# A change to a kernel

A Trainium2 kernel in raw Bass. Each change is traced through the code before it is run; then its result is given, and at the end why.

## The inputs

From the reference program:

~~~python
D_MODEL = 1024
BATCH = 1
SEQ = 512
DEPTH = 1
GRID_W = 64
CTX_LEN = 256
N_ADA = 6
DIFF_HEADS = 8
DIFF_DH = 64
Q_W = 2 * DIFF_HEADS * DIFF_DH
K_W = 2 * DIFF_HEADS * DIFF_DH
V_W = DIFF_HEADS * 2 * DIFF_DH
ATTN_OUT = V_W
Q_BLK = 128
ROPE_BASE = 10000.0
SGU_CHUNK = 128
SGU_GROUPS = 8
SGU_W = 1024
SGU_GROUP_W = SGU_W // SGU_GROUPS
Z_W = 2 * SGU_W
GATE_W = 2 * D_MODEL
IN_W = Q_W + K_W + V_W + Z_W + GATE_W
PEER_HEADS = 8
PEER_N_KEYS = 128
PEER_N_EXPERTS = PEER_N_KEYS * PEER_N_KEYS
PEER_TOPK = 16
PEER_PK_DIM = 128
PEER_Q_DIM = 2 * PEER_PK_DIM
PEER_BLK = 128
RMS_EPS = 1e-6
DEPTH_2 = 2
N_MIXERS = 2
RWKV_HEAD = 64
RWKV_HEADS = D_MODEL // RWKV_HEAD
DECAY_LORA = 64
AAA_LORA = 64
MV_LORA = 32
GATE_LORA = 160
GN_EPS = 64e-5
N_RWKV_BRANCHES = 6
ATT_HEADS = 16
QK_HEAD = 64
V_HEAD = 64
Q_LORA = 256
KV_LORA = 128
IDX_HEADS = 8
IDX_DIM = 64
TOPK_MAX = 256
Q_BLOCK = 128
DSA_IN = Q_LORA + KV_LORA + IDX_DIM + IDX_HEADS
REL_BUCKETS = 32
REL_MAX_DIST = 128
def setup_inputs(seed=0):
    out = dict(first_inputs(seed))
    for name, value in second_inputs(seed + 1).items():
        if name != "x":
            out[name + "_2"] = value
    return out
def setup_inputs(seed=0):
    import zlib
    import numpy as np
    out = dict(_drawn_inputs(seed))
    spreads = {}
    factors = {'g_pre_mix': 4.968,
     'g_post_mix': 6.045,
     'g_post_ffn': 8.0,
     'b_gate': 8.0,
     'lambda_q1': 4.087,
     'lambda_q2': 8.0,
     'lambda_k2': 3.921,
     'subln_g': 7.364,
     'sgu_ln_g': 7.849,
     'sgu_ln_b': 7.892,
     'sgu_b': 7.763,
     'rwkv_w1_2': 5.348,
     'rwkv_w2_2': 5.242,
     'rwkv_a0_2': 5.475,
     'rwkv_k_k_2': 8.0,
     'rwkv_k_a_2': 5.014,
     'rwkv_lnx_g_2': 8.0,
     'rwkv_lnx_b_2': 8.0,
     'dsa_q_norm_g_2': 8.0,
     'dsa_kv_norm_g_2': 8.0,
     'dsa_kidx_g_2': 8.0,
     'dsa_kidx_b_2': 8.0,
     'ffn_conv_b_2': 5.959}
    for name, (base, spread) in spreads.items():
        noise = np.random.default_rng([zlib.crc32(name.encode()), seed]).standard_normal(out[name].shape)
        drawn = base * np.exp(spread * noise) if base else spread * noise
        out[name] = __import__('jax').numpy.asarray(drawn.astype(out[name].dtype))
    for name, factor in factors.items():
        out[name] = (out[name] * factor).astype(out[name].dtype)
    return out
~~~

## The kernel

This version passes the check below. Parts that the changes do not touch are left out, as marked.

~~~python
from contextlib import ExitStack, contextmanager
import numpy as np
import concourse.bass as bass
from concourse import mybir
F32 = mybir.dt.float32
F32R = mybir.dt.float32r
U32 = mybir.dt.uint32
ALU = mybir.AluOpType
ACT = mybir.ActivationFunctionType
AX = mybir.AxisListType
P = 128
D = 1024
T = 512
CTX = 256
KD = D // P
TT = T // P
W = 512
# ... lines 18 to 25 left out
def phase(nc, *names, also=()):
    with ExitStack() as ctx:
        sems = [ctx.enter_context(nc.semaphore(n, num=SEM_BASE + i)) for i, n in enumerate(names)]
        yield sems
        first = min([SEM_BASE, *(sem.num for sem in also)])
        nc.all_engine_barrier(sems_to_clear=range(first, SEM_BASE + len(names)))
def gather_semaphores(nc, ctx, table, slots):
    first = GATHER_BASE[table]
    return [ctx.enter_context(nc.semaphore(f"{table}{n}_rows_loaded", num=first + n)) for n in range(slots)]
# ... lines 35 to 37 left out
    def __call__(self, ins, wait=True):
# ... lines 39 to 44 left out
def tensors(nc, ctx):
    def sb(name, shape, dt=F32):
        return ctx.enter_context(nc.sbuf_tensor(name, shape, dt, allow_name_mangling=True))
    def ps(name, shape, dt=F32):
        return ctx.enter_context(nc.psum_tensor(name, shape, dt, allow_name_mangling=True))
# ... lines 50 to 59 left out
def split_pair(nc, ctx, name, tokens=T):
    sb, _ = tensors(nc, ctx)
    return tuple(sb(f"{name}_{part}", [P, KD, tokens], F32R) for part in ("hi", "lo"))
def split_lo(dve, split, i, acc, hi_done, copied):
    cols = slice(i * P, (i + 1) * P)
    dve.wait_ge(hi_done, i + 1)
    dve.tensor_tensor(split[1][:, :, cols], acc[:, i % 2], split[0][:, :, cols].bitcast(F32), ALU.subtract).then_inc(copied, 1)
def diff_attention(nc, d, split, kept, kept_loaded):
# ... lines 68 to 71 left out
    with phase(nc, "small_loaded", "turned", "turn_copied",
# ... lines 73 to 79 left out
        sb, ps = tensors(nc, ctx)
        q, k, ident = kept
# ... lines 82 to 110 left out
            def _(sp):
                sp.dma_start(lam4[:], d["lambda4"].to_broadcast([P, 4 * DH])).then_inc(small_loaded, 16)
                sp.dma_start(gs[:], over_partitions(d["subln_g"])).then_inc(small_loaded, 16)
                sp.dma_start(v[:], d["kv"].rearrange("(t p) n -> p t n", p=P)[:, :, D:2 * D]).then_inc(v_loaded, 16)
            @block.gpsimd
            def _(pool):
                steps = Steps(pool, pool_steps)
                steps(pool.memset(mhalf[:], -0.5))
                for i in range(TT):
                    pool.wait_ge(squared, N - TT + i + 1)
                    root_reciprocal(pool, steps, ss[:, i], ss[:, i], 1e-6, mhalf[:]).then_inc(rooted, 1)
# ... lines 122 to 270 left out
def input_products(nc, d, kept, kept_loaded):
# ... lines 272 to 277 left out
    before = [sum(tiles[:b]) for b in range(NB + 1)]
# ... lines 279 to 284 left out
    with phase(nc, "r0_loaded", "r1_loaded", "r2_loaded", "r3_loaded", "r4_loaded", "r5_loaded", "r6_loaded", "r7_loaded",
# ... lines 286 to 302 left out
        sb, ps = tensors(nc, ctx)
# ... lines 304 to 333 left out
        ident = sb("ip_ident", [P, P])
# ... lines 335 to 384 left out
        def cols(b):
# ... lines 386 to 607 left out
            def _(pool):
                steps = Steps(pool, pool_steps)
                steps(pool.memset(mhalf[:], -0.5))
                steps(pool.memset(xhalf[:], -0.5))
                for n, i in enumerate(row_order):
                    pool.wait_ge(squared, n + 1)
                    root_reciprocal(pool, steps, rstd[:, i:i + 1], ss[:, i:i + 1], 1e-6, xhalf[:, i:i + 1]).then_inc(row_rooted, 1)
                for n in range(NB * KD):
                    pool.wait_ge(w_hi, n + 1)
                    pool.tensor_tensor(wl[:, n % RING], raw[:, n % RING], wh[:, n % RING].bitcast(F32),
                                       ALU.subtract).then_inc(w_lo, 1)
                    if n == 5 * KD - 1:
                        for i in range(TT):
                            pool.wait_ge(averaged, i + 1)
                            root_reciprocal(pool, steps, rs[:, i:i + 1], mv[:, i, 1:2], 1e-5, mhalf[:]).then_inc(rooted, 1)
# ... lines 623 to 738 left out
def mix_and_query(nc, d, x):
    CR, QB = 16, 4
    with phase(nc, "a0_loaded", "a1_loaded", "a2_loaded", "a3_loaded", "o0_loaded", "o1_loaded", "c0_loaded", "c1_loaded", "c2_loaded",
# ... lines 742 to 750 left out
        sb, ps = tensors(nc, ctx)
# ... lines 752 to 760 left out
        ident = sb("mq_ident", [P, P])
# ... lines 762 to 1160 left out
    sb, _ = tensors(nc, ctx)
# ... lines 1162 to 1168 left out
def expert_scores(nc, d, x, total, picked, weight, n_loaded, keyed, first):
# ... lines 1170 to 1181 left out
    with phase(nc, "u0_loaded", "u1_loaded", "u2_loaded", "u3_loaded", "u_hi", "u_lo", "h_done", "gelu_done",
# ... lines 1183 to 1194 left out
        sb, ps = tensors(nc, ctx)
        xh, xl = x
        hb = ps("ex_hb", [P, 2, T])
        with ExitStack() as own:
            sb, ps = tensors(nc, own)
# ... lines 1200 to 1221 left out
        with ExitStack() as own:
            sb, ps = tensors(nc, own)
# ... lines 1224 to 1227 left out
        sb, ps = tensors(nc, ctx)
# ... lines 1229 to 1234 left out
        ident = sb("ec_ident", [P, P])
# ... lines 1236 to 1246 left out
        with nc.Block() as block:
# ... lines 1248 to 1500 left out
            def _(dve):
# ... lines 1502 to 1545 left out
                def heads(rows):
# ... lines 1547 to 1634 left out
def expert_sums(nc, d, total, picked, weight, n_loaded, keyed, ready, next_in, next_loaded, rows_stored):
# ... lines 1636 to 1639 left out
    with phase(nc, "e0_loaded", "e1_loaded", "v0_loaded", "v1_loaded", "v_hi", "v_lo", "gated", "act_hi", "act_lo", "key_done",
# ... lines 1641 to 1645 left out
        sb, ps = tensors(nc, ctx)
# ... lines 1647 to 1656 left out
        ident = sb("jn_ident", [P, P])
# ... lines 1658 to 1673 left out
        with nc.Block() as block:
# ... lines 1675 to 1700 left out
            def _(pe):
                def body(at, first, count):
                    for m in range(count):
# ... lines 1704 to 1706 left out
                        for n in range(OB):
                            t, half = divmod(n, HALVES)
                            tok, cols = slice(t * P, (t + 1) * P), slice(half * W, (half + 1) * W)
# ... lines 1710 to 1722 left out
                for t in range(TT - 1):
                    for m in range(BODY - RING, BODY):
# ... lines 1725 to 1728 left out
                        for half in range(HALVES):
                            tok, cols = slice(t * P, (t + 1) * P), slice(half * W, (half + 1) * W)
# ... lines 1731 to 1776 left out
            def _(pool):
                steps = Steps(pool, pool_steps)
                steps(pool.memset(mhalf[:], -0.5))
                for n in range(HK):
                    if n >= RING:
                        pool.wait_ge(summed, n - RING + 2)
                    pool.indirect_dma_start(near[:, n % RING], None, d["peer_v"],
                                            bass.IndirectOffsetOnAxis(ap=picked[:, n:n + 1], axis=0)).then_inc(n_loaded[n % RING], 16)
                for i in range(TT):
                    pool.wait_ge(squared, i + 1)
                    root_reciprocal(pool, steps, st[:, i, 1:2], st[:, i, 0:1], 1e-6, mhalf[:]).then_inc(rooted, 1)
            @block.vector
            def _(dve):
# ... lines 1790 to 1814 left out
                for i in range(TT):
                    dve.wait_ge(rooted, i + 1)
                    dve.wait_ge(row_loaded[i], 16)
                    for u in range(2):
                        cols = slice(u * W, (u + 1) * W)
# ... lines 1820 to 1825 left out
def projected_ffn(nc, d, x, w, n, x_in, x_out, xT_out):
# ... lines 1827 to 1836 left out
    with phase(nc, "p0_loaded", "p1_loaded", "p2_loaded", "p3_loaded", "p_hi", "p_lo", "rows_loaded", "vec_loaded", "tile_done",
# ... lines 1838 to 1846 left out
        sb, ps = tensors(nc, ctx)
# ... lines 1848 to 1851 left out
        ident = sb("pf_ident", [P, P])
# ... lines 1853 to 1891 left out
        def cols(s):
            return slice(s * W, (s + 1) * W)
        with nc.Block() as block:
# ... lines 1895 to 2060 left out
            def _(pool):
                steps = Steps(pool, pool_steps)
                def split(b, u):
                    pool.wait_ge(w_hi, b + 1)
                    pool.tensor_tensor(wl[:, u], raw[:, u], wh[:, u].bitcast(F32), ALU.subtract).then_inc(w_lo, 1)
                def root(j, i, ready, done):
                    pool.wait_ge(ready, i + 1)
                    root_reciprocal(pool, steps, rs[:, j, i:i + 1], mv[:, j, i, 1:2], 1e-5, mhalf[:]).then_inc(done, 1)
                steps(pool.memset(mhalf[:], -0.5))
                split(0, 0)
                split(1, 1)
                for i in range(TT):
                    root(0, i, averaged, rooted)
                with pool.Fori(1, C // 2 + 1) as i:
                    split(i * 2, 0)
                    split(i * 2 + 1, 1)
                for b in range(2, DB):
                    pool.wait_ge(w_hi, C + b + 1)
                    hi, lo = slot(b)
                    pool.tensor_tensor(lo, raw[:, b % 2], hi.bitcast(F32), ALU.subtract).then_inc(w_lo, 1)
                for i in range(TT):
                    root(1, i, averaged2, rooted2)
            @block.vector
            def _(dve):
# ... lines 2085 to 2118 left out
                dve.sem_inc(h_done, 2)
                dve.wait_ge(c_loaded, 32)
                with dve.Fori(0, C // 2) as i:
                    for u in range(2):
# ... lines 2123 to 2135 left out
                        chunk = bass.ds(i * 2 + u, 1)
                        dve.tensor_tensor(hl[:, chunk, :].rearrange("p o t -> p (o t)"), h[:, u],
                                          hh[:, chunk, :].bitcast(F32).rearrange("p o t -> p (o t)"),
                                          ALU.subtract).then_inc(h_lo, 1)
# ... lines 2140 to 2143 left out
RC = 64
NC_ = T // RC
LOG_DECAY = -float(np.exp(-0.5))
def rwkv_inputs(nc, d, given, low_loaded, rows_stored):
    LOW = {3: ((0, 64, 0),), 4: ((64, 64, 1),), 5: ((128, 128, 2), (256, 32, 3))}
    ORDER = (1, 4, 3, 0, 2, 5)
# ... lines 2150 to 2159 stand in the diff
        xm = sb("ri_xm", [P, 3, KD, T])
        mid = sb("ri_mid", [P, 4, T])
        wt = sb("ri_w", [P, 2, 3, KD, P])
# ... lines 2163 to 2168 stand in the diff
        work = sb("ri_work", [P, 32, T])
        dx, xl = work[:, 8:16], work[:, 16:32].rearrange("p (u k) t -> p u k t", u=2)
        a5 = work[:, 0:10].rearrange("p (u n) t -> p u n t", u=2)
        kk, sq, nrm, kn, b, c, cp, rc, t1, t2 = (work[:, n, :] for n in range(10, 20))
        arbk = work[:, 20:28].rearrange("p (u n) t -> p u n t", u=2)
        bonus, gate = work[:, 28:30], work[:, 30:32]
        acc = ps("ri_acc", [P, 6, T])
        two = ps("ri_two", [P, 2, T])
        w_loaded, stored = (w0_loaded, w1_loaded), (stored0, stored1)
        STORES, LOADS = 4, 7
        KS = 11
        with nc.Block() as block:
            @block.sync
            def _(sp):
                def load(i, u):
                    at = bass.ds(i * (2 * P) + u * P, P)
# ... lines 2185 to 2191 left out
                def rows(name, n):
                    return name.rearrange("(q p) t -> p q t", p=P)[:, bass.ds(n, 1), :].rearrange("p o t -> p (o t)")
                def store(i, u):
                    n = i * 2 + u
                    sp.wait_ge(out_ready, n + 1)
                    sp.dma_start(d["arbk"][bass.ds(n, 1)].rearrange("o p c t -> p (o c) t"), arbk[:, u]).then_inc(stored[u], 16)
                    sp.dma_start(rows(d["bonus"], n), bonus[:, u]).then_inc(stored[u], 16)
                    sp.dma_start(rows(d["vg"][0], n), a5[:, u, 2]).then_inc(stored[u], 16)
                    sp.dma_start(rows(d["vg"][1], n), gate[:, u]).then_inc(stored[u], 16)
                load(0, 0)
                load(0, 1)
# ... lines 2203 to 2208 stand in the diff
                        store(i, u)
                        load(i + 1, u)
                for u in range(2):
                    store(KD // 2 - 1, u)
                sp.dma_start(d["pc"], pc[:]).then_inc(pc_stored, 16)
                sp.wait_ge(pc_stored, 16)
# ... lines 2215 to 2218 left out
            def _(pe):
                pe.wait_ge(low_loaded, 64)
                for j, n in enumerate((3, 4, 5)):
                    if j:
                        pe.wait_ge(mixed, KD * (j + 1))
                    for s, (col, rank, slot) in enumerate(LOW[n]):
                        if n == 5:
                            pe.wait_ge(low_ready, s + 1)
                        for k in range(KD):
                            if j == 0:
                                pe.wait_ge(mixed, k + 1)
# ... lines 2230 to 2236 stand in the diff
                    for u in range(2):
                        n = i * 2 + u
                        pe.wait_ge(w_loaded[u], i * (16 * LOADS) + 16 * LOADS)
                        for j, what in enumerate(ORDER):
                            pe.wait_ge(copied, i * 12 + (6 * u + j + 1))
# ... lines 2242 to 2245 left out
                            else:
                                parts = LOW[what]
                                for s, (_, rank, slot) in enumerate(parts):
# ... lines 2249 to 2251 left out
                            if what == 0:
                                pe.wait_ge(squared, n + 1)
                                pe.wait_ge(rooted, n + 1)
                                pe.matmul(two[:, 0, :], ones[:], sq, start=True, stop=True).then_inc(summed, 1)
# ... lines 2256 to 2258 left out
            def _(act):
                act.sem_inc(stored0, 16 * STORES)
                act.sem_inc(stored1, 16 * STORES)
                act.sem_inc(copied, 6)
                act.sem_inc(rooted, 1)
                low_funcs = (ACT.Tanh, ACT.Copy, ACT.Sigmoid, ACT.Sigmoid)
# ... lines 2265 to 2271 stand in the diff
                        n = i * 2 + u
                        q = bass.ds(n, 1)
                        act.wait_ge(slot_used, n + 1)
                        act.wait_ge(stored[u], i * (16 * STORES) + 16 * STORES)
                        for j, what in enumerate(ORDER):
                            act.wait_ge(bank_done, i * 12 + (6 * u + j + 1))
                            if what in (3, 4):
                                out = a5[:, u, what]
                                ins = act.activation(out, acc[:, j, :], ACT.Sigmoid, bias=w0[:, what - 3, q])
# ... lines 2281 to 2284 left out
                            else:
                                ins = act.activation(gate[:, u] if what == 5 else a5[:, u, what], acc[:, j, :], ACT.Copy)
                            ins.then_inc(copied, 1)
                            if what == 1:
                                act.wait_ge(copied, i * 12 + (6 * u + 7))
                                act.activation(sq, a5[:, u, 1], ACT.Square, scale=cols[:, 0, q]).then_inc(squared, 1)
                            if what == 0:
                                act.wait_ge(summed, n + 1)
                                act.wait_ge(nrm_used, n + 1)
                                act.activation(nrm, two[:, 0, :], ACT.Sqrt).then_inc(rooted, 1)
            @block.vector
            def _(dve):
                dve.sem_inc(slot_used, 2)
                dve.sem_inc(nrm_used, 1)
                dve.wait_ge(low_loaded, 64)
                dve.tensor_scalar(dx[:, :, 0:1], x[:, :, 0:1], -1.0, None, ALU.mult).then_inc(mix_steps, 1)
                def difference(k):
                    dve.tensor_tensor(dx[:, k, 1:T], x[:, k, 0:T - 1], x[:, k, 1:T], ALU.subtract).then_inc(mix_steps, 1)
                difference(0)
                for j, what in enumerate((3, 4, 5, 1, 0, 2)):
# ... lines 2305 to 2309 left out
                    for k in range(KD):
                        if j == 0:
                            if k + 1 < KD:
                                difference(k + 1)
# ... lines 2314 to 2320 stand in the diff
                c64 = c.rearrange("p (e t) -> p e t", t=RC)
                dve.memset(cp, 1.0).then_inc(parts_done, 1)
                dve.wait_ge(parts_done, 1)
                with dve.Fori(0, KD // 2) as i:
                    for u in range(2):
                        n = i * 2 + u
                        q = bass.ds(n, 1)
# ... lines 2328 to 2330 left out
                        def step(ins, wait=True):
                            nonlocal steps
                            ins.then_inc(dve_steps, 1)
                            steps += 1
                            if wait:
                                dve.wait_ge(dve_steps, base + steps)
                        def ready(what):
                            dve.wait_ge(copied, i * 12 + (6 * u + AT[what] + 7))
                        dve.wait_ge(stored[u], i * (16 * STORES) + 16 * STORES)
                        ready(1)
                        step(dve.tensor_scalar(kk, k, cols[:, 0, q], None, ALU.mult), wait=False)
# ... lines 2342 to 2349 left out
                        dve.tensor_tensor(t1, r, kn, ALU.mult).then_inc(unit_steps, 1)
                        step(dve.reciprocal(rc, c), wait=False)
                        dve.wait_ge(unit_steps, n * 3 + 1)
                        dve.tensor_scalar(t1, t1, cols[:, 2, q], None, ALU.mult).then_inc(rk_done, 1)
                        step(dve.tensor_copy(cp64[:, :, 1:RC], c64[:, :, 0:RC - 1]), wait=False)
                        step(dve.tensor_copy(pc[:, q, :].rearrange("p o e -> p (o e)"), c64[:, :, RC - 1]))
                        dve.tensor_tensor(arbk[:, u, 1], r, c, ALU.mult).then_inc(parts_done, 1)
                        dve.tensor_tensor(arbk[:, u, 3], kn, rc, ALU.mult).then_inc(parts_done, 1)
                        dve.wait_ge(rooted, n + 2)
                        step(dve.tensor_scalar(nrm, nrm, 1e-12, None, ALU.max))
                        step(dve.reciprocal(nrm, nrm))
                        dve.tensor_tensor(kk, kk, nrm, ALU.mult).then_inc(unit_steps, 1)
                        dve.wait_ge(unit_steps, n * 3 + 2)
                        dve.sem_inc(nrm_used, 1)
                        dve.scalar_tensor_tensor(arbk[:, u, 0], kk, -1.0, cp, ALU.mult, ALU.mult).then_inc(parts_done, 1)
                        dve.tensor_tensor(b, kk, a, ALU.mult).then_inc(unit_steps, 1)
                        dve.wait_ge(unit_steps, n * 3 + 3)
                        dve.tensor_tensor(arbk[:, u, 2], b, rc, ALU.mult).then_inc(parts_done, 1)
                        ready(2)
                        dve.wait_ge(rk_summed, n + 1)
# ... lines 2370 to 2378 stand in the diff
    SLOTS = 4
    with phase(nc, "small_loaded", "slot0_loaded", "slot1_loaded", "slot2_loaded", "slot3_loaded", "ba_done", "ba_masked",
               "ka_done", "ka_masked", "lv_done", "v_copied", "ab_done", "ab_copied", "k_done", "k_copied", "x_steps", "x_ready",
# ... lines 2382 to 2386 left out
            h_ready), ExitStack() as ctx:
        sb, ps = tensors(nc, ctx)
# ... lines 2389 to 2391 left out
        mask2 = sb("rc_mask2", [P, 2, RC])
        lmask = sb("rc_lmask", [P, 2, RC])
        emask = sb("rc_emask", [P, LEVELS, RC])
        eye = sb("rc_eye", [P, RC])
        ba = sb("rc_ba", [P, SLOTS, NC_, 2, RC])
        ka = sb("rc_ka", [P, SLOTS, NC_, 2, RC])
        xx = sb("rc_xx", [P, 2, 2, NC_, RC])
# ... lines 2399 to 2411 left out
        heads = [slice(RC * c, RC * c + RC) for c in range(2)]
# ... lines 2413 to 2419 left out
        with nc.Block() as block:
            @block.sync
            def _(sp):
                src = d["arbk"].rearrange("q p c t -> p q c t")
                v_src = d["vg"][0].rearrange("(q p) t -> p q t", p=P)
                def load(n):
                    s = n % SLOTS
                    sp.dma_start(ar[:, s], src[:, n, 0:2, :]).then_inc(loaded[s], 16)
                    sp.dma_start(bk[:, s], src[:, n, 2:4, :]).then_inc(loaded[s], 16)
                    sp.dma_start(vT[:, s], v_src[:, n, :]).then_inc(loaded[s], 16)
                for n in range(SLOTS):
                    load(n)
                for n in range(SLOTS, KD):
                    sp.wait_ge(r_ready, n - SLOTS + 1)
                    load(n)
# ... lines 2435 to 2688 left out
            def _(pool):
                def level_mask(n, lv):
                    pool.tensor_tensor(em[:, n % 2, lv], ba[:, n % SLOTS, :, 0, :], over(emask[:, lv]),
                                       ALU.mult).then_inc(em_ready, 1)
                def upper(n):
                    pool.tensor_tensor(xx[:, n % 2, 1], ba[:, n % SLOTS, :, 0, :], over(lmask[:, 1]),
                                       ALU.mult).then_inc(xt_steps, 1)
                def upper_eye(n):
                    pool.wait_ge(xt_steps, n + 1)
                    pool.tensor_tensor(xx[:, n % 2, 1], xx[:, n % 2, 1], over(eye[:]), ALU.add).then_inc(xt_ready, 1)
                pool.wait_ge(small_loaded, 80)
                for n in range(0, KD, 2):
                    pool.wait_ge(ba_masked, n + 1)
                    level_mask(n, 0)
                    pool.wait_ge(ba_masked, n + 2)
                    level_mask(n + 1, 0)
                    upper(n)
                    upper(n + 1)
                    upper_eye(n)
                    upper_eye(n + 1)
                    for lv in range(1, LEVELS):
                        level_mask(n, lv)
# ... lines 2711 to 2736 stand in the diff
            return sp_[:, half, 0:HQ * RC].rearrange("p (q t) -> p q t", q=HQ)
        with nc.Block() as block:
            @block.tensor
            def _(pe):
                def next_state(e):
                    for half in range(2):
                        pe.wait_ge(s_ready, 2 * (e - 1) + half + 1)
                        own = slice(half * HQ, (half + 1) * HQ)
                        for h in heads:
                            pe.matmul(state(half)[h], eye[h, :], hs[h, own, e, :], start=True, stop=False)
                        for q in range(HQ):
                            for h in heads:
# ... lines 2749 to 2756 stand in the diff
                        pe.wait_ge(s_ready, 2 * e)
                        if e > 1:
                            pe.wait_ge(y_added, e - 1)
                        for q in range(KD):
                            for h in heads:
                                mm = pe.matmul(yp[h, q, :], s[h, q, :], of(r, e)[h, q], start=True, stop=True)
                        mm.then_inc(y_done, 1)
                    m = e - 1
# ... lines 2765 to 2824 stand in the diff
                    own = slice(half * HQ, (half + 1) * HQ)
                    dve.tensor_tensor(s[:, own], src, pc[:, own, e].unsqueeze(2).to_broadcast([P, HQ, RC]),
                                      ALU.mult).then_inc(s_ready, 1)
                dve.memset(eps[:], 64e-5).then_inc(cleared, 1)
# ... lines 2829 to 2834 stand in the diff
                                dve.wait_ge(y_done, e)
                            dve.wait_ge(s_done, 2 * (e - 1) + half + 1)
                            decayed(e, half, state(half))
# ... lines 2838 to 2857 stand in the diff
                        dve.wait_ge(hi_done, o + 1)
                        dve.tensor_tensor(of(split[1], o), of(y, o), of(split[0], o).bitcast(F32),
                                          ALU.subtract).then_inc(lo_done, 1)
def rwkv_recurrence(nc, d, r, y, split):
    with ExitStack() as ctx:
        sb, _ = tensors(nc, ctx)
        gt = sb("rr_gt", [P, KD, NC_, RC])
        hs = sb("rr_hs", [P, KD, NC_, RC])
        pc = sb("rr_pc", [P, KD, NC_])
# ... lines 2867 to 2875 left out
def sparse_projections(nc, d, o):
    M = 640
    with phase(nc, "bias_loaded", "bias_done", "bias_copied", "bias_stored", "x_loaded", "w_loaded", "vec_loaded", "h_done", "h_copied", "summed", "rooted", "rows_done",
# ... lines 2879 to 2881 left out
        sb, ps = tensors(nc, ctx)
# ... lines 2883 to 2889 left out
        ident = sb("sp_ident", [P, P])
# ... lines 2891 to 2917 left out
            def _(sp):
                sp.dma_start(rb[:], d["rel_bias"]).then_inc(bias_loaded, 16)
                sp.dma_start(hot[:], d["buckets"]).then_inc(bias_loaded, 16)
                sp.dma_start(x[:], d["x4T"].rearrange("(k p) t -> p k t", p=P)).then_inc(x_loaded, 16)
                sp.dma_start(win[:], d["dsa_w_in"].rearrange("(k p) n -> p k n", p=P)).then_inc(x_loaded, 16)
                sp.dma_start(vec[:], over_partitions(d["dsa_vecs"])).then_inc(vec_loaded, 16)
                sp.dma_start(ident[:], d["ident"]).then_inc(vec_loaded, 16)
                sp.dma_start(wuq[:], d["dsa_w_uq"].rearrange("(k p) n -> p k n", p=P)).then_inc(w_loaded, 16)
                sp.dma_start(wqi[:], d["dsa_w_qidx"].rearrange("(k p) n -> p k n", p=P)).then_inc(w_loaded, 16)
                sp.dma_start(wuk[:], d["dsa_w_uk"]).then_inc(w_loaded, 16)
                sp.dma_start(wuv[:], d["dsa_w_uv"]).then_inc(w_loaded, 16)
                sp.wait_ge(bias_copied, 2)
                sp.dma_start(d["fb"], fb[:].unsqueeze(1).to_broadcast([AH, P, M])).then_inc(bias_stored, 16)
                sp.wait_ge(bias_stored, 16)
# ... lines 2932 to 2959 left out
            def _(act):
                for i in range(TT):
                    act.wait_ge(h_done, i + 1)
                    act.activation(h[:, i, :], hp[:, i, 0:DSA_IN], ACT.Copy).then_inc(h_copied, 1)
                for i in range(TT):
                    act.wait_ge(turned, i + 1)
                    act.activation(lat[:, :, i * P:(i + 1) * P], hp[:, i, 0:3 * P].rearrange("p (c t) -> p c t", c=3),
                                   ACT.Copy)
                    act.activation(o["kiT"][:, i * P:(i + 1) * P], hp[:, i, 3 * P:4 * P], ACT.Copy).then_inc(turn_copied, 1)
                for n in range(0, len(outs), 2):
                    act.wait_ge(bank_done, n + 1)
                    act.activation(outs[n][1], op[:, n % 4, :], ACT.Copy, scale=outs[n][2]).then_inc(act_copied, 1)
            @block.gpsimd
            def _(pool):
                steps = Steps(pool, pool_steps)
                steps(pool.memset(mhalf[:], -0.5))
                for i in range(TT):
                    pool.wait_ge(summed, i + 1)
                    steps(root_reciprocal(pool, steps, rt[:, i, 0:2], st[:, i, 0:2], 1e-6, mhalf[:]), wait=False)
                    root_reciprocal(pool, steps, rt[:, i, 2:3], st[:, i, 2:3], 1e-5, mhalf[:, 0:1]).then_inc(rooted, 1)
# ... lines 2980 to 3009 left out
def sparse_attention(nc, d, o, split):
# ... lines 3011 to 3020 left out
    with phase(nc, "bias_loaded", "ident_loaded", "index_done", "relu_done", "scored", "cleared", "causal", "chosen", "masked",
# ... lines 3022 to 3026 left out
        sb, ps = tensors(nc, ctx)
# ... lines 3028 to 3031 left out
        ident = sb("sa_ident", [P, P])
# ... lines 3033 to 3045 left out
            def _(sp):
                sp.dma_start(ident[:], d["ident"]).then_inc(ident_loaded, 16)
                fb = d["fb"]
                diagonals = bass.AP(fb.tensor, P - 1, [[640 - 1, P], [P * 640, AH], [1, T]])
                sp.dma_start(tb[:], diagonals).then_inc(bias_loaded, 16)
            @block.gpsimd
            def _(pool):
                pool.memset(o["am"][:, 0, :], 0.0).then_inc(cleared, 1)
                pool.wait_ge(cleared, 1)
                first = o["am"][:, 0, 0:P]
                pool.affine_select(out=first, in_=first, compare_op=ALU.is_ge, fill=-MASKED, base=0, pattern=[[-1, P]],
                                   channel_multiplier=1).then_inc(cleared, 1)
                for i in tiles:
                    pool.wait_ge(scored, IH * i)
                    last = sc[:, i, i * P:(i + 1) * P]
                    pool.affine_select(out=last, in_=last, compare_op=ALU.is_ge, fill=MASKED, base=0, pattern=[[-1, P]],
                                       channel_multiplier=1).then_inc(causal, 1)
                pool.wait_ge(cleared, 2)
                pool.wait_ge(bias_loaded, 16)
                for n in range(N):
                    h, i = job(n)
                    if h == 0 and i:
                        pool.wait_ge(masked, i)
                    if n >= 2:
                        pool.wait_ge(logits_done, n - 1)
                    pool.tensor_tensor(bm[:, n % 2, 0:width(n)], tb[:, h, 384 - i * P:T], o["am"][:, i, 0:width(n)],
                                       ALU.add).then_inc(bias_ready, 1)
# ... lines 3073 to 3199 left out
        sb, _ = tensors(nc, ctx)
# ... lines 3201 to 3205 left out
def whole_block(nc, d):
    outer = ExitStack()
    with ExitStack() as ctx:
# ... lines 3209 to 3220 left out
        sb, _ = tensors(nc, ctx)
# ... lines 3222 to 3225 left out
        given_loaded, rows_stored = [outer.enter_context(nc.semaphore(n, num=GIVEN_BASE + i)) for i, n in enumerate(("given_loaded", "x2_stored"))]
# ... lines 3227 to 3237 left out
    with ExitStack() as ctx:
# ... lines 3239 to 3241 left out
SCRATCH = {
    "mod": (1, 6 * D), "q": (T, D), "kv": (LK, 2 * D), "ga": (T, D), "gy": (T, D), "x1": (T, D), "xm": (P, D), "qp": (T, SEG * NK), "G": (ND // RB, NK, NK, RB), "act": (NK, P, ND), "x2": (T, D),
    "vg": (2, D, T), "arbk": (KD, P, 4, T), "bonus": (D, T), "pc": (P, KD, NC_),
    "x4": (T, D), "x4T": (D, T), "fb": (AH, P, 640),
}
def constants():
    f = np.float32
    c = {"ident": np.eye(P, dtype=f), "iota": np.tile(np.arange(P, dtype=f), (P, 1))}
# ... lines 3250 to 3254 left out
    c["rope"] = np.stack([np.cos(ang), np.sin(ang) * sign]).astype(f).reshape(2, TT, P, DH).transpose(2, 0, 1, 3)
    start = (np.arange(T) % RC == 0).astype(f)
# ... lines 3257 to 3262 stand in the diff
    def join(m, s, t):
        return ((s // (2 * m) == t // (2 * m)) & (s // m < t // m)).astype(f)
    c["lmask"] = np.stack([join(1, t, s), join(1, s, t)], 1)
# ... lines 3266 to 3270 left out
def lay_out(a):
    def cols(v):
        return v.reshape(KD, P).T
    out = {
        "x": a["x"][0], "ctx": a["ctx"][0], "w_ada": a["w_ada"][0],
        "b_cols": a["b_ada"][0, 0:2 * D].reshape(2 * KD, P).T, "b_late": a["b_ada"][0, 2 * D:6 * D].reshape(2, 4, W).transpose(1, 0, 2),
        "g_cols": cols(a["g_pre_mix"][0]),
        "c_cols": np.stack([cols(a["c"][0]), cols(a["c_ctx"])], 2), "w_in": a["w_in"][0],
# ... lines 3279 to 3317 left out
~~~

## The check

Each version is built for the chip and then run in the instruction-level simulator with its race detector on. The run must end, and the outputs must be finite and agree with the reference within bounds. A version can fail by a data race, a semaphore race, a deadlock, NaN or inf, wrong values, a read of memory that it has not written, or a refusal by the build. The simulator fills memory that was never written with NaN and refuses most reads of bytes that still belong to an earlier tile.

## Change 1, to the kernel above

~~~diff
--- before.py
+++ after.py
@@ -2150,10 +2150,10 @@
     AT = {n: j for j, n in enumerate(ORDER)}
     with phase(nc, "small_loaded", "w0_loaded", "w1_loaded", "mixed", "low_done", "low_ready",
                "bank_done", "copied", "decay_step", "squared", "summed", "rooted", "nrm_used", "rk_done", "rk_summed", "out_ready",
-               "slot_used", "stored0", "stored1", "pc_stored", "mix_steps", "dve_steps", "unit_steps", "parts_done") as (
+               "slot_used", "stored0", "stored1", "pc_stored", "mix_steps", "dve_steps", "unit_steps", "parts_done", "bonus_done", "bonus_steps") as (
             small_loaded, w0_loaded, w1_loaded, mixed, low_done, low_ready, bank_done, copied,
             decay_step, squared, summed, rooted, nrm_used, rk_done, rk_summed, out_ready, slot_used, stored0, stored1,
-            pc_stored, mix_steps, dve_steps, unit_steps, parts_done), ExitStack() as ctx:
+            pc_stored, mix_steps, dve_steps, unit_steps, parts_done, bonus_done, bonus_steps), ExitStack() as ctx:
         sb, ps = tensors(nc, ctx)
         x, low, mix, _ = given
         hold = sb("ri_hold", [P, GIVEN])
@@ -2163,6 +2163,7 @@
         wu = sb("ri_wu", [P, 2, 4, P])
         w0 = sb("ri_w0", [P, 2, KD])
         cols = sb("ri_cols", [P, 3, KD])
+        norm = sb("ri_norm", [P, 2, KD])
         start = sb("ri_start", [P, 2, T])
         ones = sb("ri_ones", [P, P])
         pc = sb("ri_pc", [P, KD, NC_])
@@ -2203,6 +2204,7 @@
                 sp.dma_start(w0[:], d["w0a0_cols"]).then_inc(small_loaded, 16)
                 sp.dma_start(cols[:], d["k_cols"]).then_inc(small_loaded, 16)
                 sp.dma_start(start[:], d["starts"]).then_inc(small_loaded, 16)
+                sp.dma_start(norm[:], d["lnx_cols"]).then_inc(small_loaded, 16)
                 sp.dma_start(ones[:], d["ones64"]).then_inc(small_loaded, 16)
                 with sp.Fori(0, KD // 2 - 1) as i:
                     for u in range(2):
@@ -2230,7 +2232,7 @@
                             mm = pe.matmul(two[0:rank, (1 if n == 4 else s), :], low[:, k, col:col + rank],
                                            xl[:, j % 2, k, :], start=(k == 0), stop=(k == KD - 1))
                         mm.then_inc(low_done, 1)
-                pe.wait_ge(small_loaded, 64)
+                pe.wait_ge(small_loaded, 80)
                 pe.wait_ge(mixed, 6 * KD)
                 pe.wait_ge(low_ready, 4)
                 with pe.Fori(0, KD // 2) as i:
@@ -2265,7 +2267,7 @@
                 for slot, (bank, rank) in enumerate(((0, 64), (1, 64), (0, 128), (1, 32))):
                     act.wait_ge(low_done, slot + 1)
                     act.activation(mid[0:rank, slot, :], two[0:rank, bank, :], low_funcs[slot]).then_inc(low_ready, 1)
-                act.wait_ge(small_loaded, 64)
+                act.wait_ge(small_loaded, 80)
                 act.wait_ge(mixed, 6 * KD)
                 with act.Fori(0, KD // 2) as i:
                     for u in range(2):
@@ -2314,7 +2316,7 @@
                             dve.wait_ge(mix_steps, k + 2)
                         dve.scalar_tensor_tensor(out[:, k], dx[:, k], mix[:, what, k:k + 1], x[:, k], ALU.mult,
                                                  ALU.add).then_inc(mixed, 1)
-                dve.wait_ge(small_loaded, 64)
+                dve.wait_ge(small_loaded, 80)
                 dve.wait_ge(mixed, 6 * KD)
                 dve.wait_ge(low_done, 4)
                 cp64 = cp.rearrange("p (e t) -> p e t", t=RC)
@@ -2370,9 +2372,22 @@
                         dve.tensor_tensor(bonus[:, u], two[:, 1, :], v, ALU.mult).then_inc(parts_done, 1)
                         dve.wait_ge(parts_done, n * 5 + 6)
                         ready(5)
-                        dve.sem_inc(out_ready, 1)
+                        dve.sem_inc(bonus_done, 1)
                         dve.sem_inc(slot_used, 1)
                         assert steps == KS, steps
+            @block.gpsimd
+            def _(pool):
+                pool.wait_ge(small_loaded, 80)
+                with pool.Fori(0, KD // 2) as i:
+                    for u in range(2):
+                        n = i * 2 + u
+                        q = bass.ds(n, 1)
+                        pool.wait_ge(bonus_done, n + 1)
+                        pool.tensor_tensor(bonus[:, u], bonus[:, u], norm[:, 1, q].to_broadcast([P, T]), ALU.add).then_inc(bonus_steps, 1)
+                        pool.wait_ge(bonus_steps, n * 2 + 1)
+                        pool.tensor_tensor(bonus[:, u], bonus[:, u], gate[:, u], ALU.mult).then_inc(bonus_steps, 1)
+                        pool.wait_ge(bonus_steps, n * 2 + 2)
+                        pool.tensor_tensor(gate[:, u], gate[:, u], norm[:, 0, q].to_broadcast([P, T]), ALU.mult).then_inc(out_ready, 1)
 def rwkv_chunks(nc, d, gt, hs, pc, r_all, y_all):
     LEVELS = 5
     B, K_, V_ = 0, 1, 2
@@ -2711,26 +2726,28 @@
                         level_mask(n + 1, lv)
 def rwkv_scan(nc, d, gt, hs, pc, r, y, split):
     HQ = KD // 2
-    with phase(nc, "mean_loaded", "late_loaded", "y_done", "y_added", "s_done", "s_ready", "mu_done", "centred",
-               "squared", "var_done", "var_copied", "inverted", "pre_steps", "factor_ready", "scaled", "out_ready", "hi_done",
-               "lo_done", "cleared") as (
-            mean_loaded, late_loaded, y_done, y_added, s_done, s_ready, mu_done, centred, squared, var_done,
-            var_copied, inverted, pre_steps, factor_ready, scaled, out_ready, hi_done, lo_done, cleared), ExitStack() as ctx:
+    CEN = 2
+    with phase(nc, "small_loaded", "late_loaded", "y_done", "y_added", "s_done", "s_ready", "centred", "squared", "var_done", "rooted",
+               "inverted", "spread", "divided", "gated", "out_ready", "hi_done", "lo_done", "copied", "cleared") as (
+            small_loaded, late_loaded, y_done, y_added, s_done, s_ready, centred, squared, var_done, rooted, inverted, spread,
+            divided, gated, out_ready, hi_done, lo_done, copied, cleared), ExitStack() as ctx:
         sb, ps = tensors(nc, ctx)
         s = sb("rs_s", [P, KD, RC])
         eye = sb("rs_eye", [P, RC])
         bonus = sb("rs_bonus", [P, KD, T])
         gate = sb("rs_gate", [P, KD, T])
-        cols = sb("rs_cols", [P, 2, KD])
         mean = sb("rs_mean", [P, P])
+        cen = sb("rs_cen", [P, P])
         eps = sb("rs_eps", [P, 1])
         sq = sb("rs_sq", [P, 2, KD, RC])
-        dev = sb("rs_dev", [P, 2, KD, RC])
+        dev = sb("rs_dev", [RC, 2, KD, 2])
         yp = ps("rs_yp", [P, KD, RC])
         sp_ = ps("rs_sp", [P, 2, W])
-        mp = ps("rs_mp", [P, 2, KD, RC])
-        vp = ps("rs_vp", [P, 2, KD, RC])
+        yc = ps("rs_yc", [P, CEN, KD, RC])
+        ip = ps("rs_ip", [P, KD, RC])
+        vp = ps("rs_vp", [P, 2, KD, 2])
         heads = [slice(RC * c, RC * c + RC) for c in range(2)]
+        means = mean[:].rearrange("p (c j) -> p c j", c=2)[:, :, 0]
         def of(t, e):
             return t[:, :, e * RC:(e + 1) * RC]
         def state(half):
@@ -2749,8 +2766,8 @@
                                 mm = pe.matmul(state(half)[h, q], gt[h, half * HQ + q, e, :], s[h, half * HQ + q, :],
                                                start=False, stop=(q == HQ - 1))
                         mm.then_inc(s_done, 1)
-                pe.wait_ge(mean_loaded, 32)
-                for e in range(1, NC_ + 2):
+                pe.wait_ge(small_loaded, 48)
+                for e in range(1, NC_ + 3):
                     if e < NC_ - 1:
                         next_state(e)
                     if e < NC_:
@@ -2765,60 +2782,53 @@
                     if m < NC_:
                         if m:
                             pe.wait_ge(y_added, m)
-                        if m >= 2:
-                            pe.wait_ge(centred, m - 1)
-                        pe.matmul(mp[:, m % 2], mean[:], of(y, m), start=True, stop=True).then_inc(mu_done, 1)
+                        if m >= CEN:
+                            pe.wait_ge(squared, m - CEN + 1)
+                        pe.matmul(yc[:, m % CEN], cen[:], of(y, m), start=True, stop=True).then_inc(centred, 1)
                     v = e - 2
-                    if v >= 0:
+                    if 0 <= v < NC_:
                         pe.wait_ge(squared, v + 1)
                         if v >= 2:
-                            pe.wait_ge(var_copied, v - 1)
-                        pe.matmul(vp[:, v % 2], mean[:], sq[:, v % 2], start=True, stop=True).then_inc(var_done, 1)
+                            pe.wait_ge(rooted, v - 1)
+                        for q in range(KD):
+                            mm = pe.matmul(vp[0:RC, v % 2, q, :], sq[:, v % 2, q, :], means, start=True, stop=True)
+                        mm.then_inc(var_done, 1)
+                    b = e - 3
+                    if b >= 0:
+                        pe.wait_ge(inverted, b + 1)
+                        if b:
+                            pe.wait_ge(divided, b)
+                        for q in range(KD):
+                            for c, h in enumerate(heads):
+                                mm = pe.matmul(ip[h, q, :], dev[:, b % 2, q, c:c + 1].to_broadcast([RC, RC]), eye[0:RC, :],
+                                               start=True, stop=True)
+                        mm.then_inc(spread, 1)
             @block.scalar
             def _(act):
-                act.dma_start(mean[:], d["mean64"]).then_inc(mean_loaded, 16)
-                act.dma_start(eye[:], d["eye2"]).then_inc(mean_loaded, 16)
-                act.dma_start(cols[:], d["lnx_cols"]).then_inc(late_loaded, 16)
+                act.dma_start(eye[:], d["eye2"]).then_inc(small_loaded, 16)
+                act.dma_start(cen[:], d["centre64"]).then_inc(small_loaded, 16)
+                act.dma_start(mean[:], d["mean64"]).then_inc(small_loaded, 16)
                 act.dma_start(bonus[:], d["bonus"].rearrange("(q p) t -> p q t", p=P)).then_inc(late_loaded, 16)
                 act.dma_start(gate[:], d["vg"][1].rearrange("(q p) t -> p q t", p=P)).then_inc(late_loaded, 16)
                 act.wait_ge(cleared, 1)
-                for n in range(NC_ + 3):
-                    if n >= 3:
-                        o = n - 3
+                for e in range(1, NC_ + 5):
+                    o = e - 5
+                    if o >= 0:
                         act.wait_ge(out_ready, o + 1)
                         act.activation(of(split[0], o), of(y, o), ACT.Copy).then_inc(hi_done, 1)
-                    if n < NC_:
-                        act.wait_ge(centred, n + 1)
-                        if n >= 2:
-                            act.wait_ge(var_done, n - 1)
-                        act.activation(sq[:, n % 2], of(y, n), ACT.Square).then_inc(squared, 1)
-                    if 0 < n <= NC_:
-                        v = n - 1
+                    m = e - 1
+                    if m < NC_:
+                        act.wait_ge(centred, m + 1)
+                        if m >= 2:
+                            act.wait_ge(var_done, m - 1)
+                        act.activation(of(y, m), yc[:, m % CEN], ACT.Copy).then_inc(copied, 1)
+                        act.activation(sq[:, m % 2], yc[:, m % CEN], ACT.Square).then_inc(squared, 1)
+                    v = e - 2
+                    if 0 <= v < NC_:
                         act.wait_ge(var_done, v + 1)
                         if v >= 2:
-                            act.wait_ge(factor_ready, v - 1)
-                        act.activation(dev[:, v % 2], vp[:, v % 2], ACT.Sqrt, bias=eps[:]).then_inc(var_copied, 1)
-            @block.gpsimd
-            def _(pool):
-                pool.wait_ge(late_loaded, 48)
-                n = 0
-                def columns(j):
-                    return cols[:, j, :].unsqueeze(2).to_broadcast([P, KD, RC])
-                def factors(e):
-                    nonlocal n
-                    pool.tensor_tensor(of(bonus, e), of(bonus, e), columns(1), ALU.add).then_inc(pre_steps, 1)
-                    pool.wait_ge(pre_steps, n + 1)
-                    pool.tensor_tensor(of(bonus, e), of(bonus, e), of(gate, e), ALU.mult).then_inc(pre_steps, 1)
-                    pool.wait_ge(pre_steps, n + 2)
-                    pool.tensor_tensor(of(gate, e), of(gate, e), columns(0), ALU.mult).then_inc(pre_steps, 1)
-                    pool.wait_ge(pre_steps, n + 3)
-                    n += 3
-                factors(0)
-                for e in range(NC_):
-                    if e + 1 < NC_:
-                        factors(e + 1)
-                    pool.wait_ge(inverted, e + 1)
-                    pool.tensor_tensor(of(gate, e), of(gate, e), dev[:, e % 2], ALU.mult).then_inc(factor_ready, 1)
+                            act.wait_ge(spread, v - 1)
+                        act.activation(dev[:, v % 2], vp[0:RC, v % 2], ACT.Sqrt, bias=eps[0:RC]).then_inc(rooted, 1)
             @block.vector
             def _(dve):
                 def decayed(e, half, src):
@@ -2829,6 +2839,11 @@
                 for half in range(2):
                     decayed(0, half, hs[:, half * HQ:(half + 1) * HQ, 0, :])
                 for e in range(1, NC_ + 5):
+                    o = e - 4
+                    if 0 <= o < NC_:
+                        dve.wait_ge(spread, o + 1)
+                        dve.wait_ge(copied, o + 1)
+                        dve.tensor_tensor(of(y, o), of(y, o), ip[:], ALU.mult).then_inc(divided, 1)
                     if e < NC_ - 1:
                         for half in range(2):
                             if half == 0:
@@ -2838,20 +2853,16 @@
                     if e < NC_:
                         dve.wait_ge(y_done, e)
                         dve.tensor_tensor(of(y, e), of(y, e), yp[:], ALU.add).then_inc(y_added, 1)
-                    m = e - 1
-                    if m < NC_:
-                        dve.wait_ge(mu_done, m + 1)
-                        dve.tensor_tensor(of(y, m), of(y, m), mp[:, m % 2], ALU.subtract).then_inc(centred, 1)
                     v = e - 3
                     if 0 <= v < NC_:
-                        dve.wait_ge(var_copied, v + 1)
+                        dve.wait_ge(rooted, v + 1)
                         dve.reciprocal(dev[:, v % 2], dev[:, v % 2]).then_inc(inverted, 1)
-                    o = e - 4
                     if 0 <= o < NC_:
-                        dve.wait_ge(factor_ready, o + 1)
-                        dve.wait_ge(squared, o + 1)
-                        dve.tensor_tensor(of(y, o), of(y, o), of(gate, o), ALU.mult).then_inc(scaled, 1)
-                        dve.wait_ge(scaled, o + 1)
+                        if o == 0:
+                            dve.wait_ge(late_loaded, 32)
+                        dve.wait_ge(divided, o + 1)
+                        dve.tensor_tensor(of(y, o), of(y, o), of(gate, o), ALU.mult).then_inc(gated, 1)
+                        dve.wait_ge(gated, o + 1)
                         dve.tensor_tensor(of(y, o), of(y, o), of(bonus, o), ALU.add).then_inc(out_ready, 1)
                     o = e - 5
                     if o >= 0:
@@ -3257,6 +3268,7 @@
     c["starts"] = np.tile(np.stack([1 - start, start])[None], (P, 1, 1)).astype(f)
     c["ones64"] = np.kron(np.eye(2, dtype=f), np.ones((64, 64), f))
     c["mean64"] = c["ones64"] / f(64)
+    c["centre64"] = c["ident"] - c["mean64"]
     s, t = np.arange(P)[:, None] % RC, np.arange(RC)[None]
     c["eye2"] = (s == t).astype(f)
     c["mask2"] = np.stack([s < t, s <= t], 1).astype(f)
~~~

### Trace

1. The diff, hunk by hunk.
- `rwkv_inputs` names: adds `bonus_done` and `bonus_steps`, in both lists.
- Adds `norm` [P, 2, KD], 64 bytes per partition, and its DMA on `small_loaded`.
- PE, ACT and DVE wait for `small_loaded` 80 in place of 64.
- DVE increments `bonus_done` instead of `out_ready`. A new Pool block edits `bonus[:, u]` and `gate[:, u]` and increments `out_ready`.
- `rwkv_scan`: new semaphore list. `cols` goes, `cen` arrives, and `dev` becomes [RC, 2, KD, 2]. PSUM `mp` goes, and `yc` (2 slots), `ip` and a small `vp` [P, 2, KD, 2] arrive.
- PE: centring matmul, variance with tokens on partitions, spread matmul into `ip`, loop to `NC_ + 2`.
- ACT: three small loads, copy and square out of `yc`, Sqrt into `dev`. The Pool block goes.
- DVE: multiplies `y` by `ip`, then by `gate`, then adds `bonus`.
- `constants`: adds `centre64`.

2. `rwkv_inputs` loads. `w0`, `cols`, `start`, `norm`, `ones` make 5 × 16 = 80, and all four compute engines wait for 80, the full sum. `norm` takes `d["lnx_cols"]`, which used to fill a [P, 2, KD] tensor. Closed.

3. Is the Pool's input complete? For n = 0, DVE waits `parts_done` 6: the memset gives 1 and the five products give 5. `ready(5)` then covers ACT's write of `gate[:, u]`. Only then comes `dve.sem_inc(bonus_done, 1)`. At n = 7 the wait is 41 = 1 + 40. The Pool steps use `bonus_steps` 1 and 2 for n = 0, and 15 and 16 for n = 7. Only the Pool increments that semaphore, and each increment is waited for before the next. Each Pool core rereads its own partitions, and behind a wait. Closed.

4. Can a slot be rewritten under the Pool? ACT and DVE both wait `stored[u]` at `i * 64 + 64`. It starts at 64 and grows by 64 per store group. Each group follows `sp.wait_ge(out_ready, n + 1)`, which the third Pool op raises after the second was waited for. So n = 2 writes slot 0 only after n = 0 is stored. The `arbk` and `v` stores are still ordered through `bonus_done`. Closed.

5. Values. The old scan computed (bonus + b)·gate and gate·g·(1/dev). The new Pool block stores (bonus + b)·gate, with index 1 as b, and gate·g, with index 0 as g. The scan multiplies y by 1/dev and by gate separately. Same formula.

6. Scan names: 19 strings and 19 targets, in the same order. `small_loaded` gets 3 × 16 = 48 and PE waits 48. `late_loaded` gets 32 and DVE waits 32 at `o == 0`, before the first read of `gate` and `bonus`. `eps` is covered by ACT's wait on `cleared`. SBUF shrinks: `dev` falls from 4096 to 128 bytes, `cols` gives back 64, `cen` adds 512.

7. Shapes. Variance: lhsT `sq[:, v % 2, q, :]` is [128, 64] and rhs `means` is [128, 2], columns 0 and 64 of `mean64`. The output is [64 tokens, 2 heads], each the mean over its own head. Spread: lhsT is one `dev` column broadcast to [64, 64] and rhs is `eye[0:RC]`, an identity, so out[m, t] = dev[t]. For c = 1 the rows are 0-63 and the output starts at partition 64. The Trainium skill's TensorE page takes the row tile from the operands and the column tile from the output, so tile (0, 64) is a legal pair. `cen` is symmetric, so the matmul yields y minus its mean. Nothing accumulates in `vp` or `ip`, so each `start=True` clearing written-bits loses no data.

8. Progress, NC_ = 8. PE trip e needs `squared` e-1 from ACT trip e-1, and `inverted` e-2 from DVE trip e. ACT trip e-1 needs `centred` e-1 from PE trip e-1 and `spread` e-4 from PE trip e-2. At the end PE e = 10 handles b = 7, DVE e = 11 handles o = 7, and ACT e = 12 handles o = 7. No cycle.

9. Slot reuse by bytes. `yc` slot m % 2: PE waits `squared` m-1, so square m-2 is done, and the copy before it on ACT's strict FIFO. `sq`: ACT waits `var_done` m-1. `dev`: ACT waits `spread` v-1. `ip`: PE waits `divided` b. `y`: DVE waits `copied` and `spread`. All close at byte level.

10. PSUM banks. `yp` takes 2048 bytes, `sp_` 4096, `yc` 4096 with one bank per slot, `ip` 2048. These fill six banks. `vp` is 2 × 8 × 2 × 4 = 128 bytes per partition, so both of its slots lie in a single bank. The old `vp` [P, 2, KD, RC] had 2048 bytes per slot, one bank each. Is the PE's write of one slot ordered against ACT's read of the other?

11. Take Sqrt(0) against variance matmuls(1). ACT trip 2 issues the copy and Square of m = 1 (`squared` becomes 2), then Sqrt of v = 0 reading `vp[0:RC, 0]` once `var_done` is 1. PE trip 3 has v = 1: it waits `squared` 2 and then writes `vp[0:RC, 1, q, :]`. The `rooted` wait exists only for `v >= 2`. Square(1) comes before Sqrt(0) in ACT's order, so `squared` 2 does not imply that Sqrt(0) is over.

12. Does another wait on PE order them? Before the variance matmuls, PE trip 3 has `s_ready` 6 and `y_added` 2, both from DVE trip 2. DVE first waits for `rooted` at e = 3 (v = 0), after trip 3's decay and add. `squared` 1 for `yc` is older still. `inverted` 1, which would imply Sqrt(0), is waited for only in the b = 0 part, after the variance matmuls. No ordering.

13. Middle trip, v = 4 on PE (e = 6): the waits are `squared` 5 and `rooted` 3, so Sqrt(0) to Sqrt(2) are over. Sqrt(3) is in ACT trip 5, after Square(4), and is still free. The last pair is Sqrt(6) against matmuls(7), with `rooted` 6, also open. So seven pairs are unordered in one bank, in quadrants 0 and 1 on both sides.

14. The Trainium skill's PSUM page says a TensorE write and a ScalarE read of one bank and quadrant at the same time collide even at disjoint columns, and tells authors to guard by bank and quadrant rather than by address. The two-slot protocol guards only bytes. The new `ip` and `yc` do not have this fault: `ip` is one slot fully handed over, and the `yc` slots are separate banks.

15. Weighing: the `rwkv_inputs` move, counts, shapes, values and progress all close. The fault left is the shared `vp` bank, with the PE writing slot 1 while ACT's Sqrt may read slot 0, first at v = 1. It follows from the printed waits; whether the two overlap in time depends on PE's lag, though both are released by the same `squared` increment. The forecast is a PSUM bank conflict, reported as a data race.

Verdict before the run: it fails with a data race (chance of passing: 30 in 100).

### Result

The version failed with a data race.

~~~text
PsumBankConflict: PSUM bank conflict (core 0): PE WRITE(rs_vp_21183) and the earlier Activation READ(rs_vp_21183) both use PSUM bank 6, partitions 0-31, and nothing orders them: the earlier instruction is Activation instruction #1672 and engine PE is only synchronized with Activation instructions through #1671.
Prior Instruction I-21702 : ACT Activation wait:S[var_done]>=1 out=[dt.float32@rs_dev_21178_set:[[32, 64], [1, 16]]] in=[dt.float32@rs_vp_21183_set:[[32, 64], [1, 16]], dt.float32@rs_eps_21176_set:[[1, 64], [1, 1]], 1, 0] func=ActivationFunctionType.Sqrt  update:S[rooted]++1
Current Instruction I-21323 :  PE Matmult wait:S[squared]>=2 out=[dt.float32@rs_vp_21183_set+16:[[32, 64], [1, 2]]] in=[dt.float32@rs_mean_21174_set:[[128, 128], [64, 2]], dt.float32@rs_sq_21177_set+512:[[1024, 128], [1, 64]]] start_tensor_calc=True stop_tensor_calc=True tile_size=(128, 64) tile_position=(0, 0) 
~~~

## Trying a fix

Trace steps 10 to 13 found this fault. Bank 6 is `rs_vp`. Activation #1672 is Sqrt(0), waiting `var_done` 1. The PE write waits `squared` 2 and starts at `+16`, slot 1. `squared` 2 covers ACT only through #1671, Square(1). Each slot needs its own bank.

~~~diff
--- before.py
+++ after.py
@@ -2746,5 +2746,5 @@
         yc = ps("rs_yc", [P, CEN, KD, RC])
         ip = ps("rs_ip", [P, KD, RC])
-        vp = ps("rs_vp", [P, 2, KD, 2])
+        vp = ps("rs_vp", [P, 2, KD, RC])[:, :, :, 0:2]
         heads = [slice(RC * c, RC * c + RC) for c in range(2)]
         means = mean[:].rearrange("p (c j) -> p c j", c=2)[:, :, 0]
~~~

A slot now spans 8 × 64 × 4 = 2048 bytes, so the open pairs fall in different banks, and `rooted` v - 1 already guards reuse of one slot. The view keeps the shape [P, 2, KD, 2] for both users. PSUM rises from seven banks to all eight; the message's bank 6 suggests that nothing lies below `yp`. What remains is risk in the later trips and values, which the failed run never reached. Chance of passing: 86 in 100.

The patched version passed the check.

The pass confirms that, in the simulator, the two slots in separate banks close the conflict and nothing hidden fails; the patched version was not run on a chip. It cures the fault and adds no order: PE and ACT may still work on opposite slots. It gives up the eighth bank. "Each slot needs its own bank" is too strong: a PE wait for `rooted` v before the v-th matmuls would also order the pair. No other printed place needs mending.

## Why change 1 failed

The deciding rule is that two engines must be ordered per bank × quadrant, not per byte; it comes from the message and from the Trainium skill's PSUM page. In the passing kernel, `vp = ps("rs_vp", [P, 2, KD, RC])` gave each slot a bank of its own.

A chip can be harmed too: by the PSUM page, an overlap raises `PSUM_COLLISION` (status 1004) and the colliding read mostly returns wrong data. Whether the two overlap in time on a chip is not run.

The trace in hindsight. The forecast before the run was right, and steps 10 to 13 decided it; they hold. Recounted without change: 19 names, `parts_done` 41, `bonus_steps` 15 and 16, `s_ready` 6 and the seven open pairs.

The result settles step 15's doubt over overlap for the check: a missing order is enough. The patched version's pass supports the closures in steps 2 to 9 in the simulator. Step 15 is wrong in one clause: the `squared` increment releases only the PE. Sqrt(0) waits for `var_done` 1 and follows Square(1) in ACT's order. The missing order is the same. Step 3's count of five products also assumes that the left-out DVE lines 2328 to 2330 and 2342 to 2349 do not increment `parts_done`.

To carry over. When a double-buffered PSUM tensor shrinks so that its slots fit in one 2 KiB bank, check again that each engine's access to one slot is ordered against the other engine's access to the other slot wherever both touch the same quadrant, since waits made for slot reuse reach only up to the last use of the same slot, not to a later use of the other slot.
